# A change to a kernel

A Trainium2 kernel in raw Bass. Each change is traced through the code before it is run; then its result is given, and at the end why.

## The inputs

From the reference program:

~~~python
D_MODEL = 1024
BATCH = 1
SEQ = 512
DEPTH = 1
HEAD_DIM = 64
N_HEADS = D_MODEL // HEAD_DIM
NSA_HEADS = N_HEADS // 2
SWA_HEADS = N_HEADS - NSA_HEADS
NSA_KV = 2
NSA_GROUP = NSA_HEADS // NSA_KV
SWA_KV = 2
SWA_GROUP = SWA_HEADS // SWA_KV
MIX_WIDTH = (NSA_HEADS + SWA_HEADS) * HEAD_DIM
SWA_WINDOW = 128
NSA_WINDOW = 512
CMP_LEN = 32
CMP_STRIDE = 16
CMP_HIDDEN = 256
SLC_BLOCK = 64
SLC_TOPK = 16
NSA_BRANCHES = 3
BAND_QBLOCK = 128
SLC_QCHUNK = 64
D_FF = 2816
CONV_WIDTH = 3
ROPE_THETA = 10000.0
RMS_EPS = 1e-6
NEG = -1e30
BIG = 1e9
IN_SIZES = [
    NSA_HEADS * HEAD_DIM,
    NSA_KV * HEAD_DIM, NSA_KV * HEAD_DIM,
    NSA_KV * HEAD_DIM, NSA_KV * HEAD_DIM,
    NSA_KV * HEAD_DIM, NSA_KV * HEAD_DIM,
    NSA_HEADS * NSA_BRANCHES,
    SWA_HEADS * HEAD_DIM,
    SWA_KV * HEAD_DIM, SWA_KV * HEAD_DIM,
]
IN_WIDTH = int(sum(IN_SIZES))
IN_SPLITS = [int(v) for v in np.cumsum(IN_SIZES)[:-1]]
DEPTH_2 = 2
BLOCK_Q = 128
EPS = 1e-6
NEG_INF = -1e30
def setup_inputs(seed=0):
    out = dict(first_inputs(seed))
    for name, value in second_inputs(seed + 1).items():
        if name != "x":
            out[name + "_2"] = value
    return out
def setup_inputs(seed=0):
    import zlib
    import numpy as np
    out = dict(_drawn_inputs(seed))
    spreads = {}
    factors = {'swa_sinks': 6.745,
     'conv_b': 2.997,
     'l0_mla_q_a_norm_2': 8.0,
     'l0_mla_kv_a_norm_2': 2.849,
     'l0_mla_q_norm_2': 8.0,
     'l0_mla_k_norm_2': 8.0,
     'l1_fox_q_norm_2': 4.805,
     'l1_fox_k_norm_2': 5.897}
    for name, (base, spread) in spreads.items():
        noise = np.random.default_rng([zlib.crc32(name.encode()), seed]).standard_normal(out[name].shape)
        drawn = base * np.exp(spread * noise) if base else spread * noise
        out[name] = __import__('jax').numpy.asarray(drawn.astype(out[name].dtype))
    for name, factor in factors.items():
        out[name] = (out[name] * factor).astype(out[name].dtype)
    return out
~~~

## The kernel

This version passes the check below. Parts that the changes do not touch are left out, as marked.

~~~python
from contextlib import ExitStack
import concourse.bass as bass
from concourse import mybir
P = 128
SEQ = 512
D = 1024
NT = SEQ // P
KD = D // P
DFF = 2816
KF = DFF // P
HD = 64
EPS = 1e-6
NEG = -1e30
W = 512
# ... lines 15 to 17 left out
MQK = 96
# ... lines 19 to 36 left out
        self.sem, self.n, self.base, self.before, self.newest = sem, 0, 0, 0, None
    def own(self):
        self.n += 1
        self.newest = (self.sem, self.base + self.n)
        return self.sem, 1
    def done(self, sem, value):
        self.newest = (sem, value)
        return sem, 1
# ... lines 45 to 47 left out
        self.before, self.n = self.n, 0
# ... lines 49 to 52 left out
def build(nc, A, out):
    top = ExitStack()
    sems = {}
    def sem(name):
        name = shared.get(name, (name, 0))[0]
        if name not in sems:
            sems[name] = top.enter_context(nc.semaphore(name))
        return sems[name]
# ... lines 61 to 86 left out
    def at(name, value):
        name, start = shared.get(name, (name, 0))
        return sem(name), value + start
    def sb(name, shape, dt=F32, ctx=top):
        return ctx.enter_context(nc.sbuf_tensor(name, shape, dt))
# ... lines 92 to 99 left out
    gains = sb("gains", [P, 2, D])
# ... lines 101 to 110 left out
    one = sb("one", [P, 1])
# ... lines 112 to 131 left out
    dump = sb("dump", [P, D], BF16)
    rg = var[:, 28:30]
    lay = ExitStack()
    xt_hi = sb("xt_hi", [P, KD, SEQ], F32R, lay)
    xt_lo = sb("xt_lo", [P, KD, SEQ], F32R, lay)
# ... lines 137 to 145 stand in the diff
    prob = sb("prob", [P, 4, SEQ], F32, lay)
    prob_t = sb("prob_t", [P, 2, SEQ], F32, lay)
    sb_ln = sb("sb_ln", [P, 4, SEQ], F32, lay)
    lay.close()
    lay = ExitStack()
    sb("before_cat", [P, 8 * SEQ], F32, lay)
    cat_e = sb("cat_e", [P, NT, 8 * CMP], F32, lay)
    cat_t = sb("cat_t", [P, NT, 8 * CMP], F32, lay)
    lay.close()
    lay = ExitStack()
# ... lines 156 to 165 left out
    o_ = ExitStack()
# ... lines 167 to 176 left out
    kct = sb("kct", [HD, 2, CMP], F32, u)
    vbd = sb("vbd", [P, 2, 4 * HD], F32, u)
    chid = sb("chid", [P, 2, 256], F32, u)
# ... lines 180 to 204 stand in the diff
    kf = sb("kf", [P, 8, SEQ], F32, u)
    v3 = sb("v3", [P, NT, D], F32, u)
    ck_t = sb("ck_t", [P, SEQ], BF16, u)
    pick8 = sb("pick8", [P, 8], F32, u)
    pick = sb("pick", [P, 8, P], BF16, u)
    o_ = ExitStack()
    tri = sb("tri", [P, P], F32, o_)
    ones = sb("ones", [P, P], F32, o_)
# ... lines 213 to 218 left out
    fox_rooms = dict(inv_t=sb("inv_t", [P, 2, SEQ], F32, u), o_sb=sb("o_sb", [P, 2, SEQ], F32, u),
                     inv_w=sb("inv_w", [P, 8, HD], F32, u), inv=sb("inv", [P, 8], F32, u))
    fox_rooms["p_turn"] = sb("p_turn", [P, 2, 2, 13, P], F32, u)
# ... lines 222 to 234 left out
    u.close()
    u_hold = sb("u_hold", [P, 2 * KF * SEQ], F32, lay)
    top.push(lay.pop_all())
# ... lines 238 to 244 stand in the diff
        return w.rearrange("(k p) c -> p k c", p=P)[:, kts, c0:c0 + n] if isinstance(c0, int) else \
            w.rearrange("(k p) c -> p k c", p=P)[:, kts, bass.ds(c0, n)]
    class Phase:
        def __init__(self, name, g0, groups):
# ... lines 249 to 256 stand in the diff
    for name, n in (("in1", 5), ("cmp", 2), ("out1", 2), ("up1", 11), ("down1", 6), ("in2", 5),
                    ("out2", 2), ("up2", 11), ("down2", 6), ("in3", 7), ("out3", 2), ("up3", 11), ("down3", 6)):
        phases[name] = Phase(name, g, n)
        g += n
    split, slab_used = sem("split"), sem("slab_used")
# ... lines 262 to 278 left out
    def sp_group(e, grp, slabs, stride=W):
        STRIDE[0] = stride
        for s, parts in enumerate(slabs):
            SLOT[0] = s
            sp_slab(e, 4 * grp + s, parts)
    def gain_load(e, n, wait=None):
        if wait:
            e.wait_ge(*wait)
        rows = GAINS[n]
        col = 0
        for r in rows:
            w = r.shape[-1]
            e.dma_start(gains[:, n % 2, col:col + w], r.partition_broadcast(P)).then_inc(
                sem(f"gain_full{n % 2}"), 32 // len(rows))
            col += w
# ... lines 294 to 296 left out
    def wait_apart(e, s, value):
        e.wait_ge(s, value)
# ... lines 299 to 301 left out
    def two_kt(w, c0, n):
        return [[(0, cols(w, c0, n, slice(2 * s, 2 * s + 2)))] for s in range(4)]
# ... lines 304 to 318 left out
    def _(e):
        ph = phases
        for t in range(NT):
            e.dma_start(h[:, t, :], A["x"][0, t * P:(t + 1) * P, :]).then_inc(sem(f"h_full{t}"), 16)
# ... lines 323 to 329 left out
        gain_load(e, 1, at("cmp_f", 2))
        gain_load(e, 2)
        with e.Fori(0, 2) as c:
            sp_group(e, c + ph["out1"].g0, two_kt(A["w_out"][0], c * W, W))
        gain_load(e, 3, at("n1_xn", NT))
        def mid1():
            gain_load(e, 4, at("out1_res", NT))
            gain_load(e, 5, at("n3_xn", NT))
# ... lines 338 to 351 stand in the diff
        with e.Fori(1, 6) as c:
            sp_group(e, c + (ph["in3"].g0 + 1), two_kt(A["l1_w_in_2"], c * W, W))
        gain_load(e, 8, at("n6_xn", NT))
        with e.Fori(0, 2) as c:
            sp_group(e, c + ph["out3"].g0, two_kt(A["l1_w_o_2"], c * W, W))
        sp_ffn(e, ph["up3"], ph["down3"], A["l1_w_gate_2"], A["l1_w_up_2"], 0, A["l1_w_down_2"], lambda: None)
# ... lines 358 to 361 left out
    def split_slab(e, grp, s, width):
# ... lines 363 to 367 left out
        e.tensor_scalar(w_hi[:, s, 0:width], r, 1.0, 0.0, ALU.mult, ALU.add).then_inc(split, 1)
        e.wait_ge(split, 2 * n + 1)
        e.tensor_tensor(w_lo[:, s, 0:width], r, w_hi[:, s, 0:width].bitcast(F32), ALU.subtract).then_inc(split, 1)
    def split_cols(e, grp, s, k, n):
# ... lines 372 to 377 left out
        e.tensor_scalar(view(w_hi[:, s, :]), view(raw[:, s % 2, :]), 1.0, 0.0, ALU.mult, ALU.add).then_inc(split, 1)
        e.wait_ge(split, 2 * m + 1)
        e.tensor_tensor(view(w_lo[:, s, :]), view(raw[:, s % 2, :]), view(w_hi[:, s, :].bitcast(F32)),
                        ALU.subtract).then_inc(split, 1)
# ... lines 382 to 390 left out
    def prob_at(g, x):
        n = (4 - g % 4) * P
        if x == 0:
            a = (0, 512, 896, 1152)[g % 4]
            return tok[:, a:a + n]
        if g % 2 == 0:
            a = (1280, None, 1792)[g % 4]
            return tok[:, a:a + n]
        a = (None, 0, None, 384)[g % 4]
        return scratch[:, :, :].rearrange("p a n -> p (a n)")[:, a:a + n]
# ... lines 401 to 407 left out
    class Pairs:
# ... lines 409 to 412 left out
        def is_soft(self, g):
            return g < 4 * self.soft
        def turn_round(self, g):
            return g + (2 if self.is_soft(g) else 3)
        def turned_in(self, r):
            return [g for g in (r - 2, r - 3) if 0 <= g < self.steps and self.turn_round(g) == r]
        def values_round(self, p):
            return 4 * p + (9 if p < self.soft else 10)
        def inverse_round(self, p):
            return self.turn_round(4 * p + 7) if p + 1 < self.pairs else 4 * p + 6
        def pair_in(self, r, of, pairs):
# ... lines 424 to 433 stand in the diff
        def widened(p):
            e.wait_ge(*at(f"{name}_r", p + 1))
            if p:
                e.wait_ge(*at(f"{name}_t", 4 * p + 4))
            e.tensor_copy(inv_w[:, :, :], inv[:, :].unsqueeze(2).broadcast_to([P, 8, HD])).then_inc(sem(f"{name}_iw"), 1)
        def halves(p):
            e.wait_ge(*at(f"{name}_x", p + 1))
            e.tensor_scalar(xt_hi[:, p, :], o_sb[:, p % 2, :], 1.0, 0.0, ALU.mult, ALU.add).then_inc(
                sem(f"{name}_hi"), 1)
# ... lines 443 to 455 stand in the diff
                    widened(p)
            if r in slabs:
                split_slab(e, *slabs[r], SLAB)
# ... lines 459 to 467 stand in the diff
        def one_head(hd, hh):
            e.tensor_copy(q_st[0:rows, hh, :], q_src(hd)).then_inc(sem(f"{ph}_q"), 1)
# ... lines 470 to 473 left out
        with e.Fori(1, iters) as j:
            for hh in range(2):
                e.wait_ge(*at(f"{ph}_qk", 8 * j + (4 * hh - 4)))
# ... lines 477 to 482 left out
    def _(e):
        consts = sem("consts")
        e.memset(ident[:, :], 0.0).then_inc(consts, 1)
        e.memset(one[:, :], 1.0).then_inc(consts, 1)
# ... lines 487 to 504 left out
        ph = phases
# ... lines 506 to 508 left out
        split_all(e, ph["cmp"])
        stage_queries(e, "nsa", lambda hd: heads(qt1, hd if isinstance(hd, int) else hd % 8), HD, 8,
                      [at("in1_tpa", 13), at("in1_tpd", 13), (slab_used, 4 * (ph["cmp"].g0 + 2)), at("cat_s", 1)])
        stage_queries(e, "swa", lambda hd: heads(qt1, hd + 8), HD, 4, [], ("nsa", 64))
        split_all(e, ph["out1"])
        split_all(e, ph["up1"])
        split_down(e, ph["down1"])
# ... lines 516 to 521 stand in the diff
        split_down(e, ph["down2"])
        for s in range(4):
            split_cols(e, ph["in3"].g0, s, 2, W)
# ... lines 525 to 533 left out
        for i, a in enumerate((8, 16, 64, 72, 80)):
            e.tensor_tensor(pick8[:, :], pick8[:, :] if i else ident[:, 0:8], ident[:, a:a + 8], ALU.add).then_inc(picks, 1)
            e.wait_ge(picks, i + 1)
        e.tensor_copy(pick[:, :, :], pick8[:, :].unsqueeze(2).broadcast_to([P, 8, P])).then_inc(picks, 1)
        pool_pairs(e, fox, {9 + 4 * s: (ph["out3"].g0, s) for s in range(4)})
        split_all(e, ph["out3"], 1)
# ... lines 540 to 546 stand in the diff
        alternate([(64 * i, HD, qt1[:, i, :]) for i in range(8)]),
        alternate([(0, HD, kt1[:, 0, :]), (64, HD, kt1[:, 1, :]), (128, HD, vct[:, 0, :]), (192, HD, vct[:, 1, :]),
                   (256, HD, kt1[:, 2, :]), (320, HD, kt1[:, 3, :])]),
# ... lines 550 to 553 left out
    def mla_heads(dst, h0, which):
        return alternate([(MQK * i, MQK, dst[:, h0 + i, :]) for i in range(4)], g_col[0:MQK, which:which + 1])
    T_IN2 = [
        [(0, P, (cq_hi[:, 0, :], cq_lo[:, 0, :]), "s"), (P, P, (cq_hi[:, 1, :], cq_lo[:, 1, :]), "s"),
         (QR, P, (ckv_hi[:, :], ckv_lo[:, :]), "s")],
        alternate([(P * i, P, qs[:, i, :]) for i in range(4)]),
        mla_heads(qm, 0, 0),
# ... lines 561 to 568 stand in the diff
    T_IN3.insert(1, [])
    FOX_CHUNKS = {0: 0, 2: 1, 3: 2, 4: 3}
    def t_plan(t_lists):
        plan, n = [], {"a": 0, "d": 0}
# ... lines 573 to 585 left out
    def pe_turn(e, name, plan, c, tok_waits):
# ... lines 587 to 597 left out
    def pe_project(e, name, chunks, plan, turns, tok_waits, xt, turn, hooks=None):
        g0 = phases[name].g0
# ... lines 600 to 620 left out
        def input_there(t):
            e.wait_ge(*at(f"{xt}_lo", 2 * t + 2))
# ... lines 623 to 637 left out
        for c in range(1, len(chunks)):
            for s in range(chunks[c][2]):
# ... lines 640 to 652 left out
                for x in turns.get((c, s), ()):
                    pe_turn(e, name, plan, x, tok_waits(x))
# ... lines 655 to 764 left out
    def pe_up(e, name, xt, turn):
        g0 = phases[name].g0
# ... lines 767 to 783 left out
        for T, tiles in ((slice(0, SEQ // 2), 2), (slice(SEQ // 2, SEQ), 4)):
            e.wait_ge(*at(f"{xt}_lo", 2 * tiles))
# ... lines 786 to 813 left out
    def is_turned(st, g, y):
        k = turner(st, g, y)
        n = sum(turner(st, gg, yy) == k for gg in range(g + 1) for yy in range(2) if (gg, yy) <= (g, y))
        return at(f"{st.name}_pt{k}", n)
    def turned_probs(st, g, y):
        i = 3 - g % 4
        return st.rooms["p_turn"][:, g // 4 % 2, :, i:4 * i + 1:3, y * HD:(y + 1) * HD].rearrange("p x b n -> p b x n")
    def turned_bank(g, y):
        return bank(4 + y, (4 - g % 4) * P).rearrange("p (b x n) -> p b x n", x=2, n=HD)
    def inverses_turned(st, p):
        return at(f"{st.name}_t", 4 * p + 8) if p < st.pairs - 1 else at(f"{st.name}_ri", 1)
    def turned_inverses(y):
# ... lines 826 to 832 stand in the diff
                e.wait_ge(*at(f"{name}_p", scores_free(g)))
            score(e, g // 4, 3 - g % 4, score_banks(g)).then_inc(sem(f"{name}_s"), 1)
        def turn_probs(g):
# ... lines 836 to 842 stand in the diff
            if g >= 8 and g % 4 == 0 and st.is_soft(g - 8):
                e.wait_ge(*at(f"{name}_ra", g // 4 - 1))
                e.wait_ge(*at(f"{name}_rd", g // 4 - 1))
            for kb in range(4 - g % 4):
                for x in range(2):
                    for y in range(2):
                        r = slice(y * HD, (y + 1) * HD)
# ... lines 850 to 854 left out
        def turn_inverses(p):
            e.wait_ge(*at(f"{name}_iw", p + 1))
            for i in range(NT):
                c = 2 * (3 - i)
                for y in range(2):
                    r = slice(y * HD, (y + 1) * HD)
                    m = e.transpose(turned_inverses(y)[:, i * HD:(i + 1) * HD],
                                    st.rooms["inv_w"][r, c:c + 2, :].rearrange("p c n -> p (c n)"), ident[r, r])
            return m
        def values(p):
            for g in (4 * p + 2, 4 * p + 3):
                for y in range(2):
# ... lines 867 to 872 stand in the diff
                                 st.rooms["p_turn"][:, p % 2, x, 4 * kb:3 * kb + 4, :].rearrange("p b n -> p (b n)"),
                                 start=kb == 0, stop=kb == 3)
            m.then_inc(sem(f"{name}_o"), 1)
# ... lines 876 to 881 stand in the diff
                for s, v in banks:
                    e.wait_ge(s, v)
# ... lines 884 to 887 left out
            if r == st.steps + 2 and st.soft == st.pairs:
                for y in range(2):
                    e.wait_ge(*is_turned(st, st.steps - 1, y))
# ... lines 891 to 901 left out
    def mix_scores(e, p, i, b):
# ... lines 903 to 973 left out
    att = {
        "nsa": dict(name="nsa", iters=8, look=3, dh=HD, band=False, mask=causal,
                    k=lambda hd: heads(kt1, hd // 4 + 2), v=lambda hd: columns(v1, hd // 4),
                    banks=[at("cat_fin", NT)]),
        "swa": dict(name="swa", iters=4, look=3, dh=HD, band=True, mask=causal,
                    k=lambda hd: heads(kt1, hd // 4 + 6), v=lambda hd: columns(v1, hd // 4 + 4),
                    banks=[at("nsa_ofree", 66)]),
    }
    @block.tensor
    def _(e):
# ... lines 984 to 1002 left out
        g0 = phases["cmp"].g0
# ... lines 1004 to 1056 left out
        def x_cq(k, t):
            return cq_hi[:, k, t * P:(t + 1) * P], cq_lo[:, k, t * P:(t + 1) * P]
        def x_ckv(k, t):
# ... lines 1060 to 1071 stand in the diff
        pe_down(e, "down2", "up2", turn("n7"), {1: (0,), 2: (1,)})
        g3 = phases["in3"].g0
        plan = t_plan(T_IN3)
# ... lines 1075 to 1128 left out
    def act_rstd(e, od, name, k, n, a=0, step=1):
# ... lines 1130 to 1133 left out
        e.activation(rstd[:, cs], sq_a[:, cs], ACT.Exp, scale=-0.5).then_inc(*od.done(*at(f"{name}_y", k)))
# ... lines 1135 to 1139 left out
    def act_high(e, od, name, t):
        for i in (2 * t, 2 * t + 1):
            q = i % 2
            e.wait_ge(*at(f"{name}_tp", i + 1))
            e.activation(xt_hi[:, 4 * q:4 * q + 4, t * P:(t + 1) * P],
                         bank(turn_bank(name, i)).rearrange("p (k s) -> p k s", k=4), ACT.Copy).then_inc(
# ... lines 1146 to 1188 left out
    def act_turned(e, od, name, plan, c):
        for i, (cc, (off, w, dst, kind), _, count) in enumerate(plan):
# ... lines 1191 to 1195 left out
            else:
                dst, scale = dst
# ... lines 1198 to 1212 left out
    def act_copies(e, od, name, c, ends, copy, plan, uses_tok):
        for t in range(NT):
            tile_done(e, name, c, t, ends)
            if t == 0 and c == 0:
                e.wait_ge(*at({"in1": "n0", "in2": "n5", "in3": "n7"}[name] + "_tp", 2 * NT))
            if t == 0 and uses_tok:
                before = sum(p[0] < c for p in plan)
                if before:
                    e.wait_ge(*at(f"{name}_tp", before))
            copy(t)
    def act_up(e, od, name, conv_layer):
        g0 = phases[name].g0
        def chunk(gi, even):
            first = isinstance(gi, int) and gi == 0
            for j in range(4):
# ... lines 1228 to 1231 left out
                if conv_layer:
# ... lines 1233 to 1235 left out
                    scale, bias = tap(2), tap(3)
                    if not first:
                        wait_apart(e, *at(f"{name}_lo", 2 * gi + (j % 2 - 1)))
                    e.activation(half_u[:, 2 * (j % 2) + j // 2, :], bank((ODD, EVEN)[even][j]), ACT.Identity,
                                 scale=scale, bias=bias).then_inc(*od.done(*at(f"{name}_s", 4 * gi + (j + 1))))
# ... lines 1241 to 1248 left out
            for k in range(2):
# ... lines 1250 to 1252 left out
                e.activation(high, src, ACT.Copy).then_inc(*od.done(*at(f"{name}_hi", 2 * gi + (k + 1))))
# ... lines 1254 to 1263 left out
    def steps(e, od, cfg, before, body, per):
# ... lines 1265 to 1271 left out
    def act_attend(e, od, cfg):
        name = cfg["name"]
        def probs(j, k):
# ... lines 1275 to 1277 left out
            if cfg["band"]:
                its_sink = column(sink, 2 * j + k // 4)
                wait_apart(e, *at(f"{name}_nm", 8 * j + (k + 1)))
                e.activation(esink[:, c:c + 1], its_sink, ACT.Exp, bias=nmax[:, c:c + 1]).then_inc(*od.own())
# ... lines 1282 to 1289 left out
        def turned(j, k):
# ... lines 1291 to 1294 left out
            e.activation(prob_t[:, k % 2, 0:n], bank(4 + k % 2, n), ACT.Copy).then_inc(
# ... lines 1296 to 1298 left out
    def act_pair_attend(e, od, st):
        name = st.name
        def probs(g):
            n = (4 - g % 4) * P
            for x in range(2):
                src, done = bank(score_banks(g)[x], n), at(f"{name}_p", 2 * g + x + 1)
                if st.is_soft(g):
                    c, d = 2 * (g % 4) + x, 2 * (g % 8) + x
                    e.wait_ge(*at(f"{name}_nm", 2 * g + x + 1))
                    e.activation(prob_at(g, x), src, ACT.Exp, bias=nmax[:, c:c + 1],
                                 accum_out=den[:, d:d + 1]).then_inc(*od.done(*done))
                else:
                    e.wait_ge(*at(f"{name}_s", g + 1))
                    e.activation(prob_at(g, x), src, ACT.Sigmoid, scale=-1.0).then_inc(*od.done(*done))
        def turned(g):
# ... lines 1314 to 1321 stand in the diff
                e.wait_ge(*at(f"{name}_x", p - 1))
            e.activation(st.rooms["inv_t"][:, p % 2, :].rearrange("p (i y n) -> p i y n", i=NT, y=2)[:, :, 1, :],
                         turned_inverses(1).rearrange("p (i n) -> p i n", n=HD), ACT.Copy).then_inc(
                *od.done(*at(f"{name}_ra", p + 1)))
        def high(p):
            e.wait_ge(*at(f"{name}_o", p + 1))
            e.activation(xt_hi[:, p, :], bank(6), ACT.Copy).then_inc(*od.done(*at(f"{name}_shi", p + 1 - st.soft)))
        for r in st.rounds:
            if r == 4 * st.soft and r < st.steps:
                e.preload_act_table(ACT.Sigmoid)
            if not st.is_soft(r) and r < st.steps:
                probs(r)
            for g in st.turned_in(r):
                turned(g)
            for p in st.pair_in(r, st.inverse_round, range(st.soft)):
# ... lines 1337 to 1345 left out
    def _(e):
        od = Order(sem("act_own"))
# ... lines 1348 to 1361 left out
        plan = t_plan(T_IN1)
        g0 = phases["in1"].g0
        def copy1(c):
            cp = sem("in1_copy")
            def put(t):
                last = 4 * c + t + 1
                if c in (0, 3):
                    e.activation(tok3[:, t, 0:W], bank(EVEN[t]), ACT.Copy, scale=0.125).then_inc(*od.done(cp, last))
                elif c == 1:
                    e.activation(tok3[:, t, 0:384], bank(EVEN[t], 384), ACT.Copy).then_inc(*od.own())
                    e.activation(v1[:, t, 0:P], bank(EVEN[t], P, 384), ACT.Copy).then_inc(*od.done(cp, last))
                else:
                    e.activation(tok3[:, t, 0:P], bank(EVEN[t], P), ACT.Copy).then_inc(*od.own())
                    if c == 2:
                        e.activation(gate[:, t, :], bank(EVEN[t], 24, 256), ACT.Exp, scale=-1.0).then_inc(*od.own())
                    v_at = P if c == 2 else 2 * P
                    e.activation(v1[:, t, v_at:v_at + P], bank(EVEN[t], P, P), ACT.Copy).then_inc(*od.done(cp, last))
            return put
        for c in range(5):
            act_copies(e, od, "in1", c, 4 * (g0 + c + 1), copy1(c), plan, True)
            act_turned(e, od, "in1", plan, c)
            if c == 2:
                for kv in range(2):
                    e.wait_ge(*at("cmp_raw", kv + 1))
                    e.activation(f_hi[:, kv, :, :], f_raw[:, kv, :, :], ACT.Copy).then_inc(
# ... lines 1387 to 1396 left out
        for i in range(2):
            e.wait_ge(*at("cat_tp", i + 1))
            e.activation(cat_t[:, 2 * i:2 * i + 2, :].rearrange("p a b -> p (a b)"), bank(6 + i), ACT.Copy).then_inc(
# ... lines 1400 to 1406 left out
        plan = t_plan(T_IN2)
        g2 = phases["in2"].g0
        def copy2(c):
            cp = sem("in2_copy")
            def put(t):
                last = 4 * c + t + 1
                if c == 0:
                    e.activation(tok3[:, t, 0:384], bank(EVEN[t], 384), ACT.Copy).then_inc(*od.own())
                    e.activation(k_rope[:, t, :], bank(EVEN[t], ROPE, 384), ACT.Copy).then_inc(*od.own())
                    if t:
                        e.wait_ge(*od.latest())
                    e.activation(dump[:, 0:QR], bank(EVEN[t], QR), ACT.Square, accum_out=ss[:, t:t + 1]).then_inc(
                        *od.own())
                    e.activation(dump[:, QR:QR + KVR], bank(EVEN[t], KVR, QR), ACT.Square,
                                 accum_out=ss[:, 4 + t:5 + t]).then_inc(*od.done(cp, last))
                elif c in (SQ, SK):
                    e.activation(tok3[:, t, 0:W], bank(EVEN[t]), ACT.Copy, scale=0.125 if c == SQ else 1.0).then_inc(
                        *od.done(cp, last))
                elif c == SV:
                    e.activation(v2[:, t, W:D], bank(EVEN[t]), ACT.Copy).then_inc(*od.done(cp, last))
                elif c in (Q0, Q1):
                    e.activation(tok3[:, t, 0:384], bank(EVEN[t], 384), ACT.Copy).then_inc(*od.done(cp, last))
                    act_head_squares(e, od, "in2", HEAD_CHUNKS[c], t, tok3[:, t, 0:384])
                else:
                    rows = staged("in2", c)[:, t, 0:384].rearrange("p (h d) -> p h d", d=MQK)
                    kv = bank(EVEN[t]).rearrange("p (h d) -> p h d", d=P)
                    e.activation(rows[:, :, 0:HD], kv[:, :, 0:HD], ACT.Copy).then_inc(*od.own())
                    e.activation(rows[:, :, HD:MQK], k_rope[:, t, :].unsqueeze(1).broadcast_to([P, 4, ROPE]),
                                 ACT.Copy).then_inc(*od.own())
                    a = (c == K1) * 4 * HD
                    e.activation(v2[:, t, a:a + 4 * HD].rearrange("p (h d) -> p h d", d=HD), kv[:, :, HD:P],
                                 ACT.Copy).then_inc(*od.done(cp, last))
                    act_head_squares(e, od, "in2", HEAD_CHUNKS[c], t, staged("in2", c)[:, t, 0:384])
# ... lines 1440 to 1450 stand in the diff
        act_out(e, od, "down2", "n7")
        plan = t_plan(T_IN3)
        g3 = phases["in3"].g0
        def copy3(c):
            cp = sem("in3_copy")
            def put(t):
                last = 4 * wide("in3", c) + t + 1
                if c < 5:
                    rows = tok3[:, t, :].rearrange("p (h d) -> p h d", d=HD)
                    e.activation(rows, bank(EVEN[t]).rearrange("p (h d) -> p h d", d=HD), ACT.Copy).then_inc(
                        *od.done(cp, last))
                    act_head_squares(e, od, "in3", FOX_CHUNKS[c], t, rows)
                else:
                    e.activation(v3[:, t, (c - 5) * W:(c - 4) * W], bank(EVEN[t]), ACT.Copy).then_inc(*od.done(cp, last))
            return put
        for c in range(7):
# ... lines 1467 to 1469 left out
            if c == 0:
                e.wait_ge(slab_used, 4 * (g3 + 2))
                e.activation(logit_t[:, :], bank(EVEN[0], SEQ, 0, 16), ACT.Copy).then_inc(
# ... lines 1473 to 1475 left out
                e.activation(a, a, ACT.Exp, scale=-1.0).then_inc(*od.own())
                e.wait_ge(*od.latest())
                e.activation(a, a, ACT.Ln, bias=1.0).then_inc(*od.done(*at("fox_ln", 1)))
# ... lines 1479 to 1484 left out
    def dve_refine(e, od, name, k, n, a=0, step=1):
# ... lines 1486 to 1491 left out
        e.scalar_tensor_tensor(out=r, in0=q, scalar=1.5, in1=r, op0=ALU.add, op1=ALU.mult).then_inc(*od.own())
        e.wait_ge(*od.latest())
    def dve_rstd(e, od, name, k, n, count, a=0, step=1):
        cs = slice(a, a + n * step, step)
        e.tensor_scalar(var[:, cs], ss[:, cs], 1.0 / count, EPS, ALU.mult, ALU.add).then_inc(
            *od.done(*at(f"{name}_var", k)))
        dve_refine(e, od, name, k, n, a, step)
    def dve_pair_rstd(e, od, name, p, a):
        if name not in WHOLE:
            e.tensor_tensor(ss[:, a:a + 4:2], ss[:, a:a + 4:2], ss[:, a + 1:a + 4:2], ALU.add).then_inc(*od.own())
            e.wait_ge(*od.latest())
        dve_rstd(e, od, name, p + 1, 2, D, a, 2)
    def dve_rows(e, od, name, gain, src, parts, t):
# ... lines 1505 to 1508 left out
        for x in range(parts):
            cs, a = slice(x * D // parts, (x + 1) * D // parts), 2 * t + x
            e.scalar_tensor_tensor(out=xn[:, t % 2, cs], in0=src[:, cs], scalar=rstd[:, a:a + 1],
                                   in1=gains[:, gain % 2, cs], op0=ALU.mult, op1=ALU.mult).then_inc(
                *(od.done(*at(f"{name}_xn", t + 1)) if x == parts - 1 else od.own()))
    def dve_low(e, od, name, t):
        for i in (2 * t, 2 * t + 1):
# ... lines 1516 to 1518 left out
            e.tensor_tensor(xt_lo[:, 4 * q:4 * q + 4, t * P:(t + 1) * P],
                            bank(turn_bank(name, i)).rearrange("p (k s) -> p k s", k=4), hi, ALU.subtract).then_inc(
# ... lines 1521 to 1566 left out
    def dve_turned(e, od, name, plan, c):
        for i, (cc, (off, w, dst, kind), _, count) in enumerate(plan):
# ... lines 1569 to 1574 left out
            else:
                e.wait_ge(*at(f"{name}_tp", i + 1))
                dst, scale = dst
# ... lines 1578 to 1593 left out
    def head_norms(e, od, name, c, nth, k, nh, dh, stride, after, between=None):
# ... lines 1595 to 1613 left out
    def dve_up(e, od, name, conv_layer):
        g0 = phases[name].g0
        per = 4 if conv_layer else 0
        def chunk(gi, even):
            if conv_layer:
                for j in range(4):
# ... lines 1620 to 1623 left out
                    e.wait_ge(*at(f"{name}_s", 4 * gi + (j + 1)))
                    e.scalar_tensor_tensor(out=y[:, 1:], in0=bank((ODD, EVEN)[even][j], W - 1), scalar=tap(1),
                                           in1=y[:, 1:], op0=ALU.mult, op1=ALU.add).then_inc(*od.own())
                    e.wait_ge(*od.latest())
                    e.scalar_tensor_tensor(out=y[:, 2:], in0=bank((ODD, EVEN)[even][j], W - 2), scalar=tap(0),
                                           in1=y[:, 2:], op0=ALU.mult, op1=ALU.add).then_inc(
# ... lines 1630 to 1635 left out
            else:
                for k in range(2):
                    e.wait_ge(*at(f"{name}_s", 2 * gi + (k + 1)))
                    if not (isinstance(gi, int) and gi == 0):
                        e.wait_ge(*at(f"{name}_lo", 2 * gi + (k - 1)))
# ... lines 1641 to 1646 left out
            for k in range(2):
                e.wait_ge(*at(f"{name}_hi", 2 * gi + (k + 1)))
                src = half_u[:, 2 * k + (0 if conv_layer else 1), :]
                e.tensor_tensor(hid_tile(hid_lo, 2 * gi + k), src,
                                hid_tile(hid_hi, 2 * gi + k).bitcast(F32), ALU.subtract).then_inc(
# ... lines 1652 to 1658 left out
        od.newest = at(f"{name}_lo", 22)
    def dve_attend(e, od, cfg, fin_steps, per):
# ... lines 1661 to 1675 left out
        def fin(j, k):
# ... lines 1677 to 1679 left out
            if cfg["band"]:
                e.tensor_tensor(r, den[:, c:c + 1], esink[:, c:c + 1], ALU.add).then_inc(*od.own())
# ... lines 1682 to 1692 left out
    def dve_pair_attend(e, od, st):
        name = st.name
        rooms = st.rooms
        def maxima(g):
            n, c = (4 - g % 4) * P, 2 * (g % 4)
            a, b = score_banks(g)
            e.wait_ge(*at(f"{name}_s", g + 1))
# ... lines 1700 to 1705 left out
                    e.tensor_reduce(nmax[:, c + x:c + x + 1], bank((a, b)[x], n), AX.X, ALU.max, negate=True).then_inc(
                        *od.done(*at(f"{name}_nm", 2 * g + x + 1)))
        def products(g):
# ... lines 1709 to 1718 stand in the diff
            if p:
                e.wait_ge(*at(f"{name}_iw", p))
            e.reciprocal(rooms["inv"][:, :], den[:, 8 * (p % 2):8 * (p % 2) + 8]).then_inc(
                *od.done(*at(f"{name}_r", p + 1)))
        def turned(g):
# ... lines 1724 to 1730 stand in the diff
                          turned_inverses(0).rearrange("p (i n) -> p i n", n=HD)).then_inc(
                *od.done(*at(f"{name}_rd", p + 1)))
        def scaled(p):
# ... lines 1734 to 1736 left out
            if p >= 2:
                e.wait_ge(*at(f"{name}_lo", p - 1))
            e.tensor_tensor(rooms["o_sb"][:, p % 2, :], bank(6), rooms["inv_t"][:, p % 2, :], ALU.mult).then_inc(
                *od.done(*at(f"{name}_x", p + 1)))
        def low(p):
            e.wait_ge(*at(f"{name}_shi", p + 1 - st.soft))
# ... lines 1743 to 1753 stand in the diff
                if r == 4 * p + 4:
                    inverses(p)
            for g in st.turned_in(r):
                turned(g)
            for p in st.pair_in(r, st.inverse_round, range(st.soft)):
                turned_inverse(p)
            for p in range(st.soft):
# ... lines 1761 to 1766 left out
    def _(e):
        od = Order(sem("dve_own"))
# ... lines 1769 to 1773 left out
        e.tensor_scalar(g_col[0:HD, 0:1], g_col[0:HD, 0:1], MQK ** -0.5, None, ALU.mult).then_inc(*od.own())
        e.tensor_scalar(g_mq[:, :], g_mq[:, :], MQK ** -0.5, None, ALU.mult).then_inc(*od.own())
# ... lines 1776 to 1784 left out
        for k in range(2):
            e.tensor_scalar(turn[:, :, :], ang[:, :, :], 0.15915494309189535, 0.25 * k, ALU.mult, ALU.add).then_inc(
# ... lines 1787 to 1794 left out
            for part, src in ((TWO_PI_HI, ang), (TWO_PI_MID, red), (TWO_PI_LO, red)):
                e.scalar_tensor_tensor(out=red[:, :, :], in0=turn[:, :, :], scalar=-part, in1=src[:, :, :],
                                       op0=ALU.mult, op1=ALU.add).then_inc(*od.own())
                e.wait_ge(*od.latest())
            if k:
                e.tensor_scalar(red[:, :, :], red[:, :, :], 1.5707963267948966, None, ALU.add).then_inc(*od.own())
# ... lines 1801 to 1832 left out
        def block_rows_low():
            for kv in range(2):
                e.wait_ge(*at("cmp_fh", kv + 1))
                e.tensor_tensor(f_lo[:, kv, :, :], f_raw[:, kv, :, :], f_hi[:, kv, :, :].bitcast(F32),
                                ALU.subtract).then_inc(*od.done(*at("cmp_f", kv + 1)))
        plan = t_plan(T_IN1)
# ... lines 1839 to 1873 left out
        for i, a in enumerate(halves):
            e.tensor_tensor(a, bank(4 + i).rearrange("p (t h c) -> p t h c", t=2, h=8),
                            c_add[:, 2 * i:2 * i + 2, :].unsqueeze(2).broadcast_to(shape), ALU.add).then_inc(*od.own())
# ... lines 1877 to 1879 left out
            e.tensor_tensor(a, a, rows[i].unsqueeze(3).broadcast_to(shape), ALU.subtract).then_inc(
                *od.done(*at("cat_e", i + 1)))
        for i, a in enumerate(halves):
            e.wait_ge(*at("cat_x", i + 1))
            e.tensor_tensor(a, a, c_01[:, 2 * i:2 * i + 2, :].unsqueeze(2).broadcast_to(shape), ALU.mult).then_inc(
                *od.own())
            e.wait_ge(*od.latest())
            e.tensor_reduce(sums[i], a, AX.X, ALU.add).then_inc(*od.own())
# ... lines 1888 to 1892 left out
            e.tensor_tensor(a, a, sums[i].unsqueeze(3).broadcast_to(shape), ALU.mult).then_inc(
# ... lines 1894 to 1900 left out
        def fin_nsa(j, k, r, free, value):
# ... lines 1902 to 1906 left out
            e.scalar_tensor_tensor(out=o, in0=bank(6 + k % 2, HD), scalar=r, in1=o, op0=ALU.mult,
                                   op1=ALU.add).then_inc(*od.done(free, value))
# ... lines 1909 to 1919 left out
        plan = t_plan(T_IN2)
        e.wait_ge(*at("in2_copy", 4))
        e.tensor_scalar(var[:, 0:4], ss[:, 0:4], 1.0 / QR, EPS, ALU.mult, ALU.add).then_inc(*od.own())
        e.tensor_scalar(var[:, 4:8], ss[:, 4:8], 1.0 / KVR, EPS, ALU.mult, ALU.add).then_inc(
# ... lines 1924 to 1934 left out
        def mla_norms(c):
            nth = HEAD_CHUNKS[c]
            table = m_table[:, nth // 2, :, :, :]
            def rotate_tail(t, v):
# ... lines 1939 to 1945 stand in the diff
                dve_turned(e, od, "in2", plan, step)
        dve_pair_attend(e, od, mix)
        dve_out(e, od, "out2", None, "n6", 6)
        dve_up(e, od, "up2", False)
        dve_out(e, od, "down2", None, "n7", 7)
        def forget_gates():
            e.wait_ge(*at("fox_turned", 1))
            x = decay[:, :, :]
            e.tensor_tensor(x, bank(7, 64, 64).rearrange("p (t h) -> p t h", t=NT),
                            f_bias[:, :].unsqueeze(1).broadcast_to([P, NT, 16]), ALU.add).then_inc(*od.own())
# ... lines 1956 to 1959 left out
            e.scalar_tensor_tensor(out=logf[:, :, :], in0=x, scalar=0.0, in1=logf[:, :, :], op0=ALU.min,
                                   op1=ALU.subtract).then_inc(*od.done(*at("fox_logf", 1)))
# ... lines 1962 to 1967 left out
            for j in range(2):
# ... lines 1969 to 1971 left out
                e.tensor_tensor(part[j + 1], part[j], short, ALU.subtract).then_inc(
# ... lines 1973 to 1976 left out
        plan = t_plan(T_IN3)
# ... lines 1978 to 1987 left out
def shape_constants():
    import numpy as np
    half = HD // 2
    inv = (np.float32(10000.0) ** (-np.arange(half, dtype=np.float32) / np.float32(half))).astype(np.float32)
# ... lines 1992 to 2003 left out
    for name, value in {**inputs, **shape_constants()}.items():
# ... lines 2005 to 2011 left out
~~~

## The check

Each version is built for the chip and then run in the instruction-level simulator with its race detector on. The run must end, and the outputs must be finite and agree with the reference within bounds. A version can fail by a data race, a semaphore race, a deadlock, NaN or inf, wrong values, a read of memory that it has not written, or a refusal by the build. The simulator fills memory that was never written with NaN and refuses most reads of bytes that still belong to an earlier tile.

## Change 1, to the kernel above

~~~diff
--- before.py
+++ after.py
@@ -137,9 +137,10 @@
     lay.close()
     lay = ExitStack()
     sb("under_first", [P, 4, SEQ], F32, lay)
-    km_a = sb("km_a", [MQK, 4, SEQ], F32, lay)
+    inv_t2 = sb("inv_t2", [P, 2, SEQ], F32, lay)
+    o_sb2 = sb("o_sb2", [P, 2, SEQ], F32, lay)
     sb("under_second", [P, 4, SEQ], F32, lay)
-    km_b = sb("km_b", [MQK, 4, SEQ], F32, lay)
+    v_back = sb("v_back", [P, NT, W], F32, lay)
     lay.close()
     lay = ExitStack()
     q_st = sb("q_st", [P, 2, SEQ], F32, lay)
@@ -180,25 +181,20 @@
     chid_t = sb("chid_t", [P, 2, 2, 62], F32, u)
     u.close()
     u = ExitStack()
-    o_ = ExitStack()
-    qm = sb("qm", [MQK, 8, SEQ], F32, o_)
-    o_.close()
-    o_ = ExitStack()
-    runs = sb("runs", [P, 2, 1284], F32, o_)
-    o_.close()
-    sb("under_qm", [P, 8 * SEQ], F32, u)
+    qm = sb("qm", [MQK, 8, SEQ], F32, u)
     qs = sb("qs", [P, 4, SEQ], F32, u)
     ksb = sb("ksb", [P, 4, SEQ], F32, u)
     v2 = sb("v2", [P, NT, D], F32, u)
+    km_a = sb("km_a", [MQK, 4, SEQ], F32, u)
     o_ = ExitStack()
     ckv_hi = sb("ckv_hi", [P, SEQ], F32R, o_)
     ckv_lo = sb("ckv_lo", [P, SEQ], F32R, o_)
     cq_hi = sb("cq_hi", [P, 2, SEQ], F32R, o_)
     cq_lo = sb("cq_lo", [P, 2, SEQ], F32R, o_)
+    tok_k = [sb(f"tok_k{i}", [P, NT, 4 * MQK], F32, o_) for i in range(2)]
     o_.close()
-    mix_rooms = dict(p_turn=sb("p_turn2", [P, 2, 2, 13, P], F32, u), inv_t=sb("inv_t2", [P, 2, SEQ], F32, u),
-                     o_sb=sb("o_sb2", [P, 2, SEQ], F32, u), inv_w=sb("inv_w2", [P, 8, HD], F32, u),
-                     inv=sb("inv2", [P, 8], F32, u))
+    mix_rooms = dict(p_turn=sb("p_turn2", [P, 2, 2, 13, P], F32, u), inv_t=inv_t2, o_sb=o_sb2,
+                     inv_w=sb("inv_w2", [P, 8, HD], F32, u), inv=sb("inv2", [P, 8], F32, u))
     u.close()
     u = ExitStack()
     qf = sb("qf", [P, 8, SEQ], F32, u)
@@ -238,7 +234,7 @@
     tok3 = tok[:, :].rearrange("p (t n) -> p t n", t=NT)
     f_raw = gains[:, :, :].rearrange("p a n -> p (a n)")[:, 0:2 * CMPS * 62].rearrange(
         "p (k s c) -> p k s c", k=2, s=CMPS)
-    tok_b = gains[:, :, :].rearrange("p a n -> p (a n)")[:, 0:NT * 4 * MQK].rearrange("p (t n) -> p t n", t=NT)
+    km_b = gains[0:MQK, :, :].rearrange("p a (k n) -> p (a k) n", n=SEQ)
     xn = tok[:, 0:2 * D].rearrange("p (s n) -> p s n", s=2)
     half_u = tok[:, 0:4 * W].rearrange("p (s n) -> p s n", s=4)
     def cols(w, c0, n, kts):
@@ -249,8 +245,8 @@
             self.name, self.g0, self.groups = name, g0, groups
     IN1 = [(0, 512), (512, 512), (1024, 280), (1304, 512), (1816, 256)]
     IN2 = [(416, 0, 4, 2), (512, 4, 4, 2), (384, 8, 1, 2), (512, 9, 4, 2), (384, 13, 1, 2), (512, 14, 1, 1),
-           (512, 15, 4, 2), (512, 19, 1, 1)]
-    CQ, SQ, Q0, SK, Q1, K0, SV, K1 = range(8)
+           (512, 15, 1, 1), (512, 16, 4, 2)]
+    CQ, SQ, Q0, SK, Q1, K0, K1, SV = range(8)
     HEAD_CHUNKS = {Q0: 0, Q1: 1, K0: 2, K1: 3}
     g = 0
     phases = {}
@@ -338,14 +334,14 @@
         sp_ffn(e, ph["up1"], ph["down1"], A["w_up"][0], A["w_up"][0], DFF, A["w_down"][0], mid1)
         qw, kw, iw = A["l0_mla_w_q_up_2"], A["l0_mla_w_kv_up_2"], A["l0_w_in_2"]
         slabs = (two_kt(iw, 0, 416) + two_kt(iw, 416, W) + [[(0, cols(qw, 0, 384, slice(0, 2)))]] + two_kt(iw, 928, W)
-                 + [[(0, cols(qw, 384, 384, slice(0, 2)))], [(0, cols(kw, 0, W, slice(0, 1)))]]
-                 + two_kt(iw, 1440, W) + [[(0, cols(kw, W, W, slice(0, 1)))]])
+                 + [[(0, cols(qw, 384, 384, slice(0, 2)))], [(0, cols(kw, 0, W, slice(0, 1)))],
+                    [(0, cols(kw, W, W, slice(0, 1)))]] + two_kt(iw, 1440, W))
         for i in range(ph["in2"].groups):
             sp_group(e, ph["in2"].g0 + i, slabs[4 * i:4 * i + 4])
-        gain_load(e, 6, at("in2_tp", 27))
+        sp_group(e, ph["out2"].g0, two_kt(A["l0_w_o_2"], 0, W))
+        gain_load(e, 6, at("mix_s", 16))
         gain_load(e, 7)
-        with e.Fori(0, 2) as c:
-            sp_group(e, c + ph["out2"].g0, two_kt(A["l0_w_o_2"], c * W, W))
+        sp_group(e, ph["out2"].g0 + 1, two_kt(A["l0_w_o_2"], W, W))
         sp_ffn(e, ph["up2"], ph["down2"], A["l0_w_gate_2"], A["l0_w_up_2"], 0, A["l0_w_down_2"], lambda: None)
         sp_group(e, ph["in3"].g0, two_kt(A["l1_w_in_2"], 0, W))
         sp_group(e, ph["in3"].g0 + 1, two_kt(A["l1_w_in_2"], 3 * D, 16))
@@ -424,10 +420,6 @@
             return [p for p in pairs if of(p) == r]
     fox = Pairs("fox", 8, 8, fox_rooms)
     mix = Pairs("mix", 4, 8, mix_rooms)
-    RUN_AT = (0, 513, 898, 1155)
-    def run_at(g, x):
-        a, n = RUN_AT[g % 4], (4 - g % 4) * P
-        return runs[:, x, a:a + n + 1]
     def pool_pairs(e, st, slabs):
         name, rooms = st.name, st.rooms
         inv_w, inv, o_sb = rooms["inv_w"], rooms["inv"], rooms["o_sb"]
@@ -443,13 +435,6 @@
             e.wait_ge(*at(f"{name}_hi", p + 1))
             e.tensor_tensor(xt_lo[:, p, :], o_sb[:, p % 2, :], xt_hi[:, p, :].bitcast(F32), ALU.subtract).then_inc(
                 sem(f"{name}_lo"), 1)
-        def sticks(g):
-            for x in range(2):
-                u = 2 * (g - 4 * st.soft) + x + 1
-                e.wait_ge(*at(f"{name}_sc", u))
-                r = run_at(g, x)
-                n = (4 - g % 4) * P
-                e.tensor_tensor(prob_at(g, x), r[:, 1:n + 1], r[:, 0:n], ALU.subtract).then_inc(sem(f"{name}_w"), 1)
         for r in st.rounds:
             for p in range(st.soft):
                 if r == 4 * p + 5:
@@ -459,9 +444,6 @@
             for p in range(st.soft):
                 if r == max(4 * p + 11, st.inverse_round(p) + 2):
                     halves(p)
-            if st.is_soft(r - 1) or r - 1 >= st.steps:
-                continue
-            sticks(r - 1)
     def stage_queries(e, ph, q_src, rows, iters, ready, before=None):
         for s, v in ready:
             e.wait_ge(s, v)
@@ -516,6 +498,12 @@
         for n, slab0, slabs, k in IN2:
             for i in range(slab0, slab0 + slabs):
                 split_cols(e, ph["in2"].g0 + i // 4, i % 4, k, n)
+        e.wait_ge(*at("in2_copy", 32))
+        e.memset(v_back[0:1, 0, :], 0.0).then_inc(sem("v_first"), 1)
+        e.wait_ge(*at("v_first", 1))
+        e.wait_ge(*at("v_back", 32))
+        for t in range(NT):
+            e.tensor_tensor(v2[:, t, W:D], v2[:, t, W:D], v_back[:, t, :], ALU.subtract).then_inc(sem("v_step"), 1)
         pool_pairs(e, mix, {3 + 4 * s: (ph["out2"].g0, s) for s in range(4)})
         split_all(e, ph["out2"], 1)
         split_all(e, ph["up2"])
@@ -540,7 +528,7 @@
         split_all(e, ph["up3"])
         split_down(e, ph["down3"])
     def staged(name, c):
-        return tok_b if name == "in2" and c == K0 else tok3
+        return tok_k[c - K0] if name == "in2" and c in (K0, K1) else tok3
     def alternate(items, scale=None):
         return [(off, w, (dst, scale), "ad"[i % 2]) for i, (off, w, dst) in enumerate(items)]
     T_IN1 = [
@@ -561,8 +549,8 @@
         alternate([(P * i, P, ksb[:, i, :]) for i in range(4)]),
         mla_heads(qm, 4, 0),
         mla_heads(km_a, 0, 1),
+        mla_heads(km_b, 0, 1),
         [],
-        mla_heads(km_b, 0, 1),
     ]
     T_IN3 = [alternate([(P * i, P, (qf, kf)[c // 2][:, 4 * (c % 2) + i, :]) for i in range(4)],
                        g_col[:, 2 + c // 2:3 + c // 2]) for c in range(4)] + [[], []]
@@ -826,7 +814,7 @@
         return bank(4 + y, NT * HD, P)
     def output_free(st, p):
         return at(f"{st.name}_x", p + 1) if p < st.soft else at(f"{st.name}_slo", p + 1 - st.soft)
-    def pe_pair_attend(e, st, score, value, start, banks):
+    def pe_pair_attend(e, st, score, value, start, banks, later=()):
         name = st.name
         def scores(g):
             if g >= 2:
@@ -836,7 +824,7 @@
             if st.is_soft(g):
                 e.wait_ge(*at(f"{name}_p", 2 * g + 2))
             else:
-                e.wait_ge(*at(f"{name}_w", 2 * (g - 4 * st.soft) + 2))
+                e.wait_ge(*at(f"{name}_sc", 2 * (g - 4 * st.soft) + 2))
             if g:
                 for y in range(2):
                     e.wait_ge(*is_turned(st, g - 1, y))
@@ -867,6 +855,8 @@
                     e.wait_ge(*is_turned(st, g, y))
             if p:
                 e.wait_ge(*output_free(st, p - 1))
+            if p == st.soft:
+                e.wait_ge(*at("v_step", NT))
             for kb in range(4):
                 for x in range(2):
                     m = e.matmul(ps[x * HD:(x + 1) * HD, 6 * W + kb * P:7 * W], value(p, x, kb),
@@ -876,6 +866,9 @@
         for s, v in start:
             e.wait_ge(s, v)
         for r in st.rounds:
+            if r == 1:
+                for s, v in later:
+                    e.wait_ge(s, v)
             if r < st.steps:
                 scores(r)
             if r == 1:
@@ -1060,12 +1053,13 @@
             return ckv_hi[:, t * P:(t + 1) * P], ckv_lo[:, t * P:(t + 1) * P]
         x2 = {Q0: x_cq, Q1: x_cq, K0: x_ckv, K1: x_ckv}
         pe_project(e, "in2", [(*chunk, x2.get(c, x_model)) for c, chunk in enumerate(IN2)], t_plan(T_IN2),
-                   {(SQ, 2): (CQ,), (Q0, 0): (SQ,), (SK, 2): (Q0,), (Q1, 0): (SK,), (SV, 1): (Q1,), (SV, 3): (K0,)},
+                   {(SQ, 2): (CQ,), (Q0, 0): (SQ,), (SK, 2): (Q0,), (Q1, 0): (SK,), (SV, 1): (Q1,), (SV, 2): (K0,), (SV, 3): (K1,)},
                    lambda c: [at("in2_copy", 4 * c + 4)]
                    + ([at("in2_tok", 4 if c == CQ else 4 * HEAD_CHUNKS[c] + 8)] if c == CQ or c in HEAD_CHUNKS else []),
                    "n5", turn("n5"))
         heads_of = lambda v: lambda p, x, kb: v[:, kb, (2 * p + x) * HD:(2 * p + x + 1) * HD]
-        pe_pair_attend(e, mix, mix_scores, heads_of(v2), [at("in2_tpa", 12), at("in2_tpd", 15), at("in2_copy", 32)], [])
+        pe_pair_attend(e, mix, mix_scores, heads_of(v2), [at("in2_tpa", 10), at("in2_tpd", 13), at("in2_copy", 32)], [],
+                       [at("in2_tpa", 12), at("in2_tpd", 15)])
         pe_out_direct(e, "out2", [at("mix_lo", 2), at("mix_lo", 4), at("mix_slo", 2), at("mix_slo", 4)],
                       turn("n6"), {1: (0,), 2: (1,)})
         pe_up(e, "up2", "n6", turn("n6"))
@@ -1314,8 +1308,11 @@
             for y in range(2):
                 if turner(st, g, y) == "a":
                     e.wait_ge(*at(f"{name}_t", g + 1))
-                    e.activation(turned_probs(st, g, y), turned_bank(g, y), ACT.Copy).then_inc(
-                        *od.done(*is_turned(st, g, y)))
+                    if st.is_soft(g):
+                        op = e.activation(turned_probs(st, g, y), turned_bank(g, y), ACT.Copy)
+                    else:
+                        op = e.activation(turned_probs(st, g, y), turned_bank(g, y), ACT.Identity, scale=-1.0, bias=1.0)
+                    op.then_inc(*od.done(*is_turned(st, g, y)))
         def inverses(p):
             e.wait_ge(*inverses_turned(st, p))
             if p >= 2:
@@ -1440,11 +1437,13 @@
             return put
         ends = [4 * g2 + s0 + slabs for _, s0, slabs, _ in IN2]
         for c in range(8):
-            act_copies(e, od, "in2", c, ends[c], copy2(c), plan, c not in (K0, SV))
+            act_copies(e, od, "in2", c, ends[c], copy2(c), plan, c not in (K0, K1, SV))
             if c == CQ or c in HEAD_CHUNKS:
                 act_rstd(e, od, "in2", 1 if c == CQ else HEAD_CHUNKS[c] + 2, 8 if c == CQ else 16)
-            for x in {Q1: (), K0: (Q1, K0), SV: ()}.get(c, (c,)):
+            for x in {Q1: (), K0: (), K1: (Q1, K0), SV: (K1,)}.get(c, (c,)):
                 act_turned(e, od, "in2", plan, x)
+        e.dma_start(v_back[1:P, :, :], v2[0:P - 1, :, W:D]).then_inc(sem("v_back"), 16)
+        e.dma_start(v_back[0:1, 1:NT, :], v2[P - 1:P, 0:NT - 1, W:D]).then_inc(sem("v_back"), 16)
         act_pair_attend(e, od, mix)
         act_out(e, od, "out2", "n6")
         act_up(e, od, "up2", False)
@@ -1709,10 +1708,8 @@
             n, h = (4 - g % 4) * P, g - 4 * st.soft
             for x in range(2):
                 e.wait_ge(*at(f"{name}_p", 2 * g + x + 1))
-                if h >= 4:
-                    e.wait_ge(*at(f"{name}_w", 2 * (h - 4) + x + 1))
-                e.tensor_tensor_scan(run_at(g, x)[:, 0:n][:, ::-1], prob_at(g, x)[:, ::-1],
-                                     one[:, 0:1].broadcast_to([P, n]), 1.0, ALU.mult, ALU.mult).then_inc(
+                keep = prob_at(g, x)[:, ::-1]
+                e.tensor_tensor_scan(keep, keep, one[:, 0:1].broadcast_to([P, n]), 1.0, ALU.mult, ALU.mult).then_inc(
                     *od.done(*at(f"{name}_sc", 2 * h + x + 1)))
         def inverses(p):
             e.wait_ge(*at(f"{name}_p", 8 * p + 8))
@@ -1724,7 +1721,11 @@
             for y in range(2):
                 if turner(st, g, y) == "d":
                     e.wait_ge(*at(f"{name}_t", g + 1))
-                    e.tensor_copy(turned_probs(st, g, y), turned_bank(g, y)).then_inc(*od.done(*is_turned(st, g, y)))
+                    if st.is_soft(g):
+                        op = e.tensor_copy(turned_probs(st, g, y), turned_bank(g, y))
+                    else:
+                        op = e.tensor_scalar(turned_probs(st, g, y), turned_bank(g, y), -1.0, 1.0, ALU.mult, ALU.add)
+                    op.then_inc(*od.done(*is_turned(st, g, y)))
         def turned_inverse(p):
             e.wait_ge(*inverses_turned(st, p))
             e.tensor_copy(rooms["inv_t"][:, p % 2, :].rearrange("p (i y n) -> p i y n", i=NT, y=2)[:, :, 0, :],
@@ -1743,11 +1744,6 @@
             e.tensor_tensor(xt_lo[:, p, :], bank(6), xt_hi[:, p, :].bitcast(F32), ALU.subtract).then_inc(
                 *od.done(*at(f"{name}_slo", p + 1 - st.soft)))
         for r in st.rounds:
-            if r == 4 * st.soft and r < st.steps:
-                e.wait_ge(*at(f"{name}_s", r + 1))
-                for g in range(r, r + 4):
-                    n = (4 - g % 4) * P
-                    e.memset(runs[:, :, RUN_AT[g % 4] + n:RUN_AT[g % 4] + n + 1], 1.0).then_inc(*od.own())
             if r < st.steps:
                 (maxima if st.is_soft(r) else products)(r)
             for p in range(st.soft):
@@ -1939,7 +1935,7 @@
                 swapped_halves(e, od, v[:, :, HD:MQK], 4, ROPE // 2, table[:, 0, t, :], table[:, 1, t, :], rot,
                                lambda: od.done(*at("in2_tok", 4 * nth + t + 5)))
             head_norms(e, od, "in2", c, nth, nth + 2, 4, MQK, MQK, rotate_tail)
-        for step in (CQ, SQ, (Q0,), Q0, SK, (Q1,), (K0,), Q1, K0, (K1,), K1):
+        for step in (CQ, SQ, (Q0,), Q0, SK, (Q1,), (K0,), (K1,), Q1, K0, K1):
             if isinstance(step, tuple):
                 mla_norms(step[0])
             else:
~~~

### Trace

1. Hunks, in order.
 - The `lay` overlay: `km_a`/`km_b` give way to `inv_t2`, `o_sb2` and `v_back`.
 - The `u` overlay: `runs` and `under_qm` go, `qm` and `km_a` become plain buffers, and two `tok_k` buffers appear under `p_turn2`.
 - `tok_b` over `gains` becomes `km_b` over `gains`.
 - `IN2`, the chunk order and the SP slabs: K1 now precedes SV.
 - SP: out2 group 0 precedes `gain_load` 6, which waits for `mix_s` 16.
 - Pool: `sticks` and `run_at` go. A subtraction of `v_back` from `v2` is added, with semaphores `v_first`, `v_back` and `v_step`.
 - `staged` and `T_IN2` follow the new order.
 - PE: waits on `mix_sc` in place of `mix_w`, waits on `v_step`, and gets `later` waits at round 1.
 - ACT and DVE: non-soft turns evacuate `1 - x`. ACT issues two DMAs. DVE scans in place and drops its memset of `runs`.

2. Algebra. The old weight was w_j = R_{j+1} - R_j, with R the product of keeps from the right and R = 1 past the end. With C_j = 1 - R_j, the sum of (C_j - C_{j+1}) v_j equals the sum of C_j (v_j - v_{j-1}), with v_{-1} = 0. Key 128t + p lies at partition p of tile t. `v_back[1:P] <- v2[0:P-1]` gives the predecessor inside a tile, `v_back[0:1, 1:NT] <- v2[P-1:P, 0:NT-1]` gives it across tiles, and the memset covers key 0. The stick pairs 4 to 7 use columns 512 to 1023, which is `W:D`. A masked key has keep 1, hence C = 0. The values agree.

3. The in-place scan. Input and output are the same reversed view, so each element is read before its own result is written there. The data operand and output are SBUF and the carry is internal. PE now waits for `mix_sc` 2h + 2, where h = g - 16. For g = 16 that is 2, and DVE makes increments 1 and 2 there. For g = 31 it is 32, the last one. The counts close.

4. `tok_k` and `p_turn2`. In bytes per partition, `ckv` and `cq` take 4096 + 8192 and `tok_k` takes 2 × 6144, in all 24576, under `p_turn2`'s 26624. The old `u` was 49152 (`under_qm`, `qs`, `ksb`, `v2`) + 26624 + 8192 + 2048 + 32. The new one is 57344 + 26624 + 2048 + 32, the same total. Could a turn overwrite `tok_k` early? `turned_in(r)` gives g = 0 at r = 2, and the `later` waits on `in2_tpa` 12 and `in2_tpd` 15 stand at r = 1. That closes it.

5. `km_b` over `gains`. `gains[0:MQK]` holds 2 × 1024 floats per partition, hence 4 × 512. Gain 6 would overwrite it, but SP waits for `at("mix_s", 16)`, which means the scores of all four soft pairs are finished. Out2 group 0 is placed ahead of that wait, and its slabs are split at Pool rounds 3, 7, 11 and 15, so the soft rounds do not need anything behind the gain load. No cycle shows.

6. The ACT DMAs: who writes their source? `copy2(SV)` writes `e.activation(v2[:, t, W:D], bank(EVEN[t]), ACT.Copy).then_inc(*od.done(cp, last))`, with `last` = 29 to 32. Then `act_turned` runs for `{... SV: (K1,)}`, and the next printed line is `e.dma_start(v_back[1:P, :, :], v2[0:P - 1, :, W:D])`. No wait for `in2_copy` 32 stands in front of it.

7. Can something else order that read behind the copies? The `act_turned(K1)` evacuations depend on transposes issued at `(SV, 3)`. Their listed token wait is `in2_copy` 4·6 + 4 = 28, the K1 copies, which says nothing of 29 to 32. Part of `act_turned` is left out, but its printed purpose is evacuating K1 transposes, not publishing SV. The Pool wait `at("in2_copy", 32)` holds Pool, not the ACT queue. The Trainium skill (PSUM, engine versus sequencer instructions) states that the sequencer waits only for earlier instructions to be dispatched, not completed. A DMA issued from ACT therefore has no completion order with an ACTIVATE ahead of it. This kernel itself uses `e.wait_ge(*od.latest())` where ACT depends on its own write. On the printed lines the DMAs read `v2[:, :, W:D]` unordered with its writes, tile 3 above all.

8. The destination of the same DMAs. `under_first` (8 KiB), `inv_t2` + `o_sb2` (8 KiB) and `under_second` (8 KiB) put `v_back` at 24 KiB, which is `xt_lo` k = 4 to 7. SV now reads `xt_lo` last. ACT's SV copies wait through `tile_done` for the SV matmuls, so the old reads are finished before the DMA write. Later `low(4)` writes `xt_lo[:, 4]`, but PE waits for `v_step` 4 before `values(4)`, and `low` is downstream of `mix_o` through `mix_shi`. Both ends close. The semaphore `v_back` reaches 32 only with both DMAs complete, so Pool's subtraction follows both, and its in-place write of `v2` is behind their reads.

9. `inv_t2` and `o_sb2` now lie over `xt_hi`: `inv_t2` on k = 4 and 5, `o_sb2` on k = 6 and 7. `high(4)` writes k = 4 after `mix_o` 5. `values(4)` waits for `output_free(3)`, which is `mix_x` 4, so `scaled(2)` and `scaled(3)` have finished reading `inv_t2`. That part closes.

10. `high(6)` writes `xt_hi[:, 6]`, which is `o_sb2[:, 0]`, and `high(7)` writes `o_sb2[:, 1]`. Pool's `halves(2)` and `halves(3)` read these slots, finishing with `mix_lo` 3 and 4. Is there a path from those reads to ACT? `scaled(3)` waits only for `mix_lo` 2. `values(6)` and `values(7)` wait for `mix_slo`, made by DVE. `mix_lo` 4 is awaited in `pe_out_direct`, after the attention.

11. Did the old code have such a path? `sticks` incremented `mix_w` in Pool order, and PE waited for it. `halves(2)` stands at round max(19, 17 + 2) = 19 and `halves(3)` at max(23, 22 + 2) = 24, with later sticks behind both. The change removes that chain exactly when it moves `o_sb2` under `xt_hi`. `widened(3)` at round 17 precedes both reads, so its `mix_iw` does not replace the chain. No printed wait orders ACT's write against Pool's read. In time Pool is probably far ahead, but nothing enforces it.

12. Legality. The Pool operands `v2` and `v_back` are SBUF and fp32. ACT Identity with scale -1 and DVE `tensor_scalar` read PSUM and write SBUF. Neither DMA touches PSUM. `v_back` row 0 of tile 0 comes from the memset and the rest from the DMAs, so every byte is written before Pool reads it. These close.

13. Ranking. The missing completion wait before ACT's DMA from `v2` is met first, as in2 ends, and does not depend on a rare schedule. The unordered reuse of `o_sb2` by `high(6)` and `high(7)` comes later and is the same kind of fault. No space, count or algebra fault was found. The forecast is a data race, first on `v2`; the remaining doubt is the unprinted part of `act_turned`.

Verdict before the run: it fails with a data race (chance of passing: 12 in 100).

### Result

The version failed with a data race.

~~~text
RaceCondition: Single-core race (core 0)
READ(v2) without proper synchronization with prior op WRITE(v2) which is Activation instruction #592, but this READ is only synchronized with Activation instructions through #588. The current op is SDMA packets on HWDGE queue of Activation (qActDynamicHW) engines 0 (#20 on engine 0).
Prior Instruction I-12137 : ACT Activation wait:S[slab_used]>=124 out=[dt.float32@v2_set+3584:[[4096, 128], [1, 512]]] in=[dt.float32@ps_set+2560:[[4096, 128], [1, 512]], 0, 1, 0] func=ActivationFunctionType.Copy  update:S[in2_copy]++1
Current Instruction I-12142 : ACT DMACopy out=[dt.float32@v_back_set+2048:[[2048, 127], [512, 4], [1, 512]]] in=[dt.float32@v2_set+512:[[4096, 127], [1024, 4], [1, 512]]] queue=qActDynamicHW mode=Copy oob_is_err=True cce_op=AluOpType.bypass single_packet=False ant_dge_precooked=False  update:S[v_back]+=16
~~~

## Trying a fix

Steps 6 and 7 found it: DMA I-12142 reads v2 while ACT is synchronized only through #588; write #592 is I-12137, an SV copy. ACT must wait for in2_copy 32. Steps 10 and 11 need mix_lo 3 and 4 before high(6) and high(7).

~~~diff
--- before.py
+++ after.py
@@ -1323,4 +1323,6 @@
         def high(p):
             e.wait_ge(*at(f"{name}_o", p + 1))
+            if p >= st.soft + 2:
+                e.wait_ge(*at(f"{name}_lo", p + 1 - st.soft))
             e.activation(xt_hi[:, p, :], bank(6), ACT.Copy).then_inc(*od.done(*at(f"{name}_shi", p + 1 - st.soft)))
         for r in st.rounds:
@@ -1443,4 +1445,5 @@
             for x in {Q1: (), K0: (), K1: (Q1, K0), SV: (K1,)}.get(c, (c,)):
                 act_turned(e, od, "in2", plan, x)
+        e.wait_ge(*at("in2_copy", 32))
         e.dma_start(v_back[1:P, :, :], v2[0:P - 1, :, W:D]).then_inc(sem("v_back"), 16)
         e.dma_start(v_back[0:1, 1:NT, :], v2[P - 1:P, 0:NT - 1, W:D]).then_inc(sem("v_back"), 16)
~~~

Count 32 is the last SV copy, already issued by ACT, so both DMAs read finished data without a cycle. The mix_lo waits put Pool's last reads of each o_sb2 slot before ACT overwrites it; Pool reaches halves(3) at round 24 without needing high(6). No space or count changes. The first race could still hide another one in the new overlays, in the early round 0 scores or in a left-out line, so some doubt remains. Chance of passing: 76 in 100.

The patched version passed the check.

The run confirms that the patched version passes the check; it was not run on a chip. The patch cures the fault: both DMAs now start after the four SV copies, and the change stays whole. The `mix_lo` waits hold `high(6)` and `high(7)` behind Pool, as the reuse requires on the printed lines; no run tested them alone, so their need is not proven by a run, and a left-out line could already order the two.

## Why change 1 failed

The deciding rule is on a page of the Trainium skill, the PSUM page on engine and sequencer instructions: the sequencer waits for earlier instructions to be dispatched, not to complete. Being later in ACT's program therefore does not order a DMA behind an ACTIVATE. Before the change no DMA on the printed lines read `v2`; its printed reader was PE, which waits for all the copies in the start list of `pe_pair_attend`. On a chip the DMA could fetch old `v2` bytes and give wrong differences. How often is not run.

The trace in hindsight. The forecast was right. Steps 6 and 7 decided it, and they hold.

Step 7 leaned on left-out parts of `act_turned`. Step 8 leaned on the body of `tile_done`, where the message shows `slab_used>=124`, equal to 4·26 + 20.

The second suspected fault, of steps 10 and 11, was not reported, since the run stopped at the first. The patched version rules it out: `high(6)` waits for `mix_lo` 3 and `high(7)` for `mix_lo` 4 before they overwrite the slots of `o_sb2`. That it would have failed by itself is not run.

To carry over. When a change lets an engine issue a DMA that reads bytes which the same engine's compute instructions write, or that overwrites bytes which they read or write, look on that issuing queue, behind those instructions and ahead of the DMA, for an explicit drain or for a wait for their completion semaphore or for a semaphore that is raised only after it; a wait that only another engine makes does not order the DMA.
